# A change to a kernel

A Trainium2 kernel in raw Bass. Each change is traced through the code before it is run; then its result is given, and at the end why.

## The inputs

From the reference program:

~~~python
D_MODEL = 1024
BATCH = 1
SEQ = 256
DEPTH = 2
D_FF = 2816
CHUNK = 128
A_GROUPS = 8
A_GROUP_DIM = 128
A_WIDTH = A_GROUPS * A_GROUP_DIM
B_HEAD_DIM = 64
B_WIDTH = D_MODEL
B_HEADS = B_WIDTH // B_HEAD_DIM
DECAY_LORA = 64
AAA_LORA = 64
MV_LORA = 32
GATE_WIDTH = 2 * D_MODEL
SHIFT_WIDTH_FIRST = 3 * B_WIDTH + DECAY_LORA + AAA_LORA
SHIFT_WIDTH_REST = SHIFT_WIDTH_FIRST + MV_LORA
IN_WIDTH_FIRST = GATE_WIDTH + 2 * A_WIDTH + SHIFT_WIDTH_FIRST
IN_WIDTH_REST = GATE_WIDTH + 2 * A_WIDTH + SHIFT_WIDTH_REST
NORM_EPS = 1e-6
LN_EPS = 1e-5
GN_EPS = 64e-5
_first_inputs = first_inputs
_narrow_inputs = first_inputs
GRID_W = 64
CTX_LEN = 256
N_MIXERS = 3
HEAD_DIM = 64
ROPE_BASE = 10000.0
ROPE_PAIRS_PER_AXIS = HEAD_DIM // 4
Q_BLOCK = 128
NEG_INF = -1e30
DIFF_HEADS = D_MODEL // (2 * HEAD_DIM)
NA_HEADS = D_MODEL // HEAD_DIM
NA_KH_MAX = 8
NA_KW = 16
SWA_HEADS = D_MODEL // HEAD_DIM
SWA_KV_HEADS = SWA_HEADS // 4
SWA_WINDOW = 128
CONV_W = 3
def setup_inputs(seed=0):
    out = dict(first_inputs(seed))
    for name, value in second_inputs(seed + 1).items():
        if name != "x":
            out[name + "_2"] = value
    return out
def setup_inputs(seed=0):
    import zlib
    import numpy as np
    out = dict(_drawn_inputs(seed))
    spreads = {}
    factors = {'ada_b_2': 2.918,
     'norm_mix_2': 5.543,
     'ffn_conv_b_2': 7.887,
     'a_subln_2': 5.155,
     'b_rpb_2': 4.207}
    for name, (base, spread) in spreads.items():
        noise = np.random.default_rng([zlib.crc32(name.encode()), seed]).standard_normal(out[name].shape)
        drawn = base * np.exp(spread * noise) if base else spread * noise
        out[name] = __import__('jax').numpy.asarray(drawn.astype(out[name].dtype))
    for name, factor in factors.items():
        out[name] = (out[name] * factor).astype(out[name].dtype)
    return out
~~~

## The kernel

This version passes the check below. Parts that the changes do not touch are left out, as marked.

~~~python
from contextlib import ExitStack, contextmanager
import numpy as np
import concourse.bass as bass
from concourse import mybir
F32 = mybir.dt.float32
F32R = mybir.dt.float32r
ACT = mybir.ActivationFunctionType
ALU = mybir.AluOpType
AX = mybir.AxisListType
P = 128
D = 1024
T = 256
NT = T // P
# ... lines 14 to 16 left out
LORA = 64
MV = 32
CHUNK = 64
HEADS = 16
HD = 64
SHIFT = (3 * D + 2 * LORA, 3 * D + 2 * LORA + MV)
UNIT = 2048
RAW, SPLIT = 2, 4
# ... lines 25 to 37 left out
def constants():
    a = np.arange(P)
    row, col = a[:, None], a[None, :]
# ... lines 41 to 63 left out
    ar = (t // 64).astype(np.float32)[:, None] * inv
# ... lines 65 to 72 left out
V_W0, V_A0, V_KK, V_KA, V_RK, V_GNG, V_GNB, V_LNG, V_LNB, V_V0 = range(10)
V_FINAL, V_OUT = 20, 21
NVEC = V_OUT + 1
# ... lines 76 to 79 left out
NCOL = G_SUB + 1
def stream_plan():
    plan, at = {}, 0
# ... lines 83 to 95 left out
PLAN, NUNITS = stream_plan()
PB_END = [PLAN[f"gate_a{l}"][0] for l in range(2)]
# ... lines 98 to 100 left out
Q_PART, K_PART, V_PART = range(3)
# ... lines 102 to 112 left out
class Counts:
    def __init__(self, eng, sems):
        self.eng, self.sems = eng, sems
        self.base, self.local, self.i, self.per = {}, {}, None, {}
    def next(self, view, k=1):
        if self.i is None:
            self.base[view] = self.base.get(view, 0) + k
            return self.base[view]
        self.local[view] = self.local.get(view, 0) + k
        return self.i * self.per[view] + (self.base.get(view, 0) + self.local[view])
    @contextmanager
    def loop(self, n, per):
        with self.eng.Fori(0, n) as i:
            self.i, self.per, self.local = i, per, {}
            yield i
            assert self.local == per, (self.local, per)
# ... lines 129 to 135 stand in the diff
        top = nc.sbuf_base
        base = (top + 63) // 64 * 64
        place = {"at": base}
        def sb(name, shape, dt=F32, at=None):
            size = 4 * int(np.prod(shape[1:]))
            if at is None:
                at = place["at"]
                place["at"] += (size + 31) // 32 * 32
# ... lines 144 to 149 stand in the diff
        ADW = sb("ADW", [P, ADA_SLOTS, UNIT], at=ring)
        X = sb("X", [P, NT, D])
        HA_hi, HA_lo = sb("HA_hi", [P, KT, T], F32R), sb("HA_lo", [P, KT, T], F32R)
        K_ = sb("K_", [P, NCONST])
        COL = sb("COL", [P, NCOL])
        SS = sb("SS", [P, 32])
        RS = sb("RS", [P, 32])
        ST = sb("ST", [P, 64])
        RN = ST[:, 60:62]
        BN = sb("BN", [P, NT, HEADS])
        GAM = sb("GAM", [P, 32])
        MODC = sb("MODC", [P, 2, 4, KT, 2])
        MODS = sb("MODS", [P, 2, 2, KT, 2])
        CB = sb("CB", [P, KT, 32])
        GT = sb("GT", [P, 2, 2, 2, KT])
        arena = place["at"]
        KB = 1024
        def ar(name, kib, shape, dt=F32):
            return sb(name, shape, dt, at=arena + int(kib * KB))
# ... lines 169 to 171 left out
        BC = ar("BC", 64, [P, 2, D])
        TF = ar("TF", 72, [P, 2, 512])
        HB_hi, HB_lo = ar("HB_hi", 78, [P, KT, T], F32R), ar("HB_lo", 86, [P, KT, T], F32R)
        R, K, V = ar("R", 0, [P, NT, D]), ar("K", 8, [P, NT, D]), ar("V", 16, [P, NT, D])
        KK, AA = ar("KK", 24, [P, NT, D]), ar("AA", 32, [P, NT, D])
# ... lines 177 to 189 stand in the diff
        LG = ar("LG", 72, [P, 8, 256])
        XX, TM = ar("XX", 40, [P, 8, 2, CHUNK]), ar("TM", 44, [P, 8, CHUNK])
        PM, U = ar("PM", 46, [P, 2, 4, CHUNK]), ar("U", 48, [P, 2, 4, CHUNK])
# ... lines 193 to 198 left out
        QTX, QTC = ar("QTX", 8, [P, KT, T]), ar("QTC", 16, [P, KT, T])
# ... lines 200 to 203 left out
        SC = ar("SC", 0, [P, 2, 2, 512])
# ... lines 205 to 220 left out
        MM = ctx.enter_context(nc.psum_tensor("MM", [P, 2, 512], F32))
        M = [MM[:, i, :] for i in range(2)]
        A4 = [ACC[0][:, 0, :], ACC[0][:, 1, :], ACC[1][:, 0, :], ACC[1][:, 1, :]]
# ... lines 224 to 236 stand in the diff
                 "s_zero", "wst_land", "va_ready", "gelu_ready", "gate_ready", "const_land", "x_land",
                 "ctx_land", "cc_land", "cc_ready", "mod_stored", "lam_ready", "lam_exp",
                 "lam_land", "q_ready", "sc_ready", "max_ready", "prob_ready", "mix_ready", "at_ready",
# ... lines 240 to 242 left out
        sem = {n: ctx.enter_context(nc.semaphore(n)) for n in names}
        block = ctx.enter_context(nc.Block())
        def row(v):
            return vecs[v:v + 1, :].broadcast_to([P, D])
        def whole(t):
            return t[:, :, :].rearrange("p t n -> p (t n)")
        def heads(t):
            return t[:, :, :].rearrange("p t (h d) -> p (t h) d", d=HD)
        def shifted(l, n):
            if n == 0:
                return LOR[:, :, 0:SHIFT[l] - 3 * D], SHIFT[l] - 3 * D, 3 * D
            half = (n - 1) % 2
            return (R, K, V)[(n - 1) // 2][:, :, 512 * half:512 * half + 512], 512, 512 * (n - 1)
# ... lines 256 to 260 left out
        def place(n, at=0):
# ... lines 262 to 285 left out
        def _(eng):
            for u in range(RAW):
                eng.dma_start(raw[:, u, :], wstream[u]).then_inc(sem[f"land{u}"], 16)
            def stream(a, b):
                for u in range(a, a + a % RAW):
                    eng.wait_ge(sem["lo_ready"], u + 1 - RAW)
                    eng.dma_start(raw[:, u % RAW, :], wstream[u]).then_inc(sem[f"land{u % RAW}"], 16)
                with eng.Fori((a + 1) // RAW, b // RAW) as i:
                    for s in range(RAW):
                        eng.wait_ge(sem["lo_ready"], i * RAW + (s + 1 - RAW))
                        eng.dma_start(raw[:, s, :], wstream[bass.ds(i * RAW + s, 1), :, :]
                                      .rearrange("a p n -> p (a n)")).then_inc(sem[f"land{s}"], 16)
                for u in range(b // RAW * RAW, b):
                    eng.wait_ge(sem["lo_ready"], u + 1 - RAW)
                    eng.dma_start(raw[:, u % RAW, :], wstream[u]).then_inc(sem[f"land{u % RAW}"], 16)
            def modulation(l):
                for n in range(ADA_UNITS):
                    if n < ADA_SLOTS:
                        eng.wait_ge(sem["unit_done"], PB_END[l] - SPLIT + n // 2 + 1)
                    else:
                        eng.wait_ge(sem["ada_used"], ADA_UNITS * l + n + 1 - ADA_SLOTS)
                    eng.dma_start(ADW[:, ada_slot(l, n), :], wada[ADA_UNITS * l + n]) \
# ... lines 308 to 316 stand in the diff
        @block.tensor
        def _(pe):
            c = Counts(pe, sem)
            def phase():
                pe.drain().then_inc(sem["phase_done"], 1)
                pe.wait_ge(sem["phase_done"], c.next("phase_done", 4))
# ... lines 323 to 325 left out
            def unit_wide(h_hi, h_lo, part, width=512, tiles=NT, mid=None):
                pe.wait_ge(sem["lo_ready"], c.next("lo_ready"))
# ... lines 328 to 340 left out
            def block_wide(h_hi, h_lo, fresh=False, between=None, **k):
                pe.wait_ge(sem[f"acc_free{st['b'] % 2}"], c.next(f"acc_free{st['b'] % 2}"))
# ... lines 343 to 360 left out
            def down(mid=None):
                for n in range(2):
                    pe.wait_ge(sem[f"acc_free{(st['b'] + n) % 2}"], c.next(f"acc_free{(st['b'] + n) % 2}"))
                for j in range(FT // 2 - 2):
                    pe.wait_ge(sem["feat_ready"], c.next("feat_ready"))
                    pe.wait_ge(sem["lo_ready"], c.next("lo_ready"))
# ... lines 367 to 371 left out
                for j in (FT // 2 - 2, FT // 2 - 1):
                    pe.wait_ge(sem["feat_ready"], c.next("feat_ready"))
                    pe.wait_ge(sem["lo_ready"], c.next("lo_ready"))
# ... lines 375 to 394 left out
            def features(src, wait):
# ... lines 396 to 410 left out
            def row_rates(s, first=False):
# ... lines 412 to 415 left out
                last.then_inc(sem["rb_ready"], 1)
# ... lines 417 to 442 left out
            def mixer(l):
# ... lines 444 to 446 left out
                pe.wait_ge(sem["lora_tanh"], c.next("lora_tanh"))
# ... lines 448 to 451 left out
                if l:
                    for t in range(NT):
                        last = pe.transpose(bank[0:MV, T + P * t:T + P * t + P], LOR[:, t, P:P + MV], ident())
                last.then_inc(sem["tp_ready"], 1)
                st["tp"] += 1
# ... lines 457 to 463 stand in the diff
                        for n in range(2):
                            last = mm(ACC[st["b"] % 2][:, n, :], LORT[:, part, P * t:P * t + P],
                                      w[:, 512 * n:512 * n + 512], start=True, stop=True)
                        last.then_inc(sem["acc_ready"], 1)
                        st["b"] += 1
                def sums(t, tri):
                    if tri == C_TRIX:
                        pe.wait_ge(sem["sig_ready"], c.next("sig_ready"))
                    pe.wait_ge(sem[f"acc_free{st['b'] % 2}"], c.next(f"acc_free{st['b'] % 2}"))
                    for n in range(2):
                        last = mm(ACC[st["b"] % 2][:, n, :], K_[:, tri:tri + P], T1[:, t, 512 * n:512 * n + 512],
# ... lines 475 to 488 stand in the diff
                sums(1, C_TRIX)
                for t in range(NT):
                    for q in range(KT):
                        last = mm(M[0][:, 4 * q + 2 * t:4 * q + 2 * t + 2], T1[:, t, P * q:P * q + P],
                                  K_[:, C_CHUNK:C_CHUNK + 2], start=True, stop=True)
                last.then_inc(sem["gam_ready"], 1)
                mod_units(l, 6, 8)
# ... lines 496 to 503 left out
                if l:
                    pe.transpose(M[0][0:CHUNK, 0:P], GT[:, :, :, :, :].rearrange("p l w s k -> p (l w s k)"),
                                 ident()).then_inc(sem["gt_ready"], 1)
# ... lines 507 to 510 left out
                for t in range(NT):
                    pe.wait_ge(sem[f"acc_free{st['b'] % 2}"], c.next(f"acc_free{st['b'] % 2}"))
# ... lines 513 to 515 left out
                    last.then_inc(sem["acc_ready"], 1)
# ... lines 517 to 528 left out
            def mod_units(l, a, b):
                for n in range(a, b):
                    group, k = divmod(n, 8)
                    bank = MOD_BANK[group]
                    pe.wait_ge(sem[f"ada_land{n % ADA_SLOTS}"], c.next(f"ada_land{n % ADA_SLOTS}", 16))
                    for j in range(4):
                        last = mm(bank[32 * j:32 * j + 32, :], CB[:, k, :],
                                  ADW[:, ada_slot(l, n), 512 * j:512 * j + 512], start=k == 0, stop=k == 7)
                    last.then_inc(sem["ada_used"], 1)
            def mod_sums(l, group):
                pe.wait_ge(sem["ada_copied"], 3 * l + group + 1)
# ... lines 540 to 544 left out
                last.then_inc(sem["ada_sum"], 1)
            def wkv_parallel(l, g, t):
# ... lines 547 to 572 left out
                for h in range(2):
                    pe.wait_ge(sem["xt_ready"], c.next("xt_ready"))
                    for n in range(4):
                        for tok in CHUNKS:
                            last = mm(TP[h][tok, CHUNK * n:CHUNK * n + CHUNK], XX[tok, 4 * h + n, 1, :],
# ... lines 578 to 583 stand in the diff
                            mm((M, Y_)[a][n % 2][side(ch, n), place(n)], LG[tok, n, P + CHUNK * a:P + CHUNK * a + CHUNK],
                               V[tok, t, head(g, n)], start=n < 2, stop=False)
                for j in range(1, 6):
# ... lines 587 to 778 left out
        class Side:
# ... lines 780 to 793 left out
            def pair(self):
                self.b += 1
                return ACC[(self.b - 1) % 2]
# ... lines 797 to 799 left out
            def acc_free(self):
                return sem[f"acc_free{(self.b - 1) % 2}"]
# ... lines 802 to 814 left out
        def _(act):
            e = Side(act)
            c = e.c
            def phase():
                act.drain().then_inc(sem["phase_done"], 1)
                act.wait_ge(sem["phase_done"], c.next("phase_done", 4))
# ... lines 821 to 826 left out
                    act.activation(w_hi[:, s, :], unit, ACT.Copy).then_inc(sem["hi_ready"], 1)
# ... lines 828 to 832 left out
                last.then_inc(sem["ss_ready"], 1)
                root(2)
            def root(n, dst=None, at=0):
                act.wait_ge(sem["rs_pre"], c.next("rs_pre"))
# ... lines 837 to 849 left out
                last.then_inc(sem["ss_ready"], 1)
# ... lines 851 to 858 left out
                last.then_inc(sem["ss_ready"], 1)
# ... lines 860 to 909 left out
            def evacuate(dst, name, func=ACT.Identity, width=512, ahead=2):
# ... lines 911 to 915 left out
                act.drain().then_inc(e.acc_free(), 1)
                split(ahead)
            def cols(t, j):
                return t[:, :, 512 * j:512 * j + 512]
            def mod_copy(l, group):
                act.wait_ge(sem["ada_used"], ADA_UNITS * l + 8 * group + 8)
                act.activation(ADAS[:, group % 2, :], MOD_BANK[group][:, :], ACT.Copy).then_inc(sem["ada_copied"], 1)
            def wkv(l, n):
# ... lines 924 to 933 left out
                for j in range(1, 6):
# ... lines 935 to 943 left out
                    if n >= 2 and j in (2, 3):
                        act.wait_ge(sem["ada_used"], ADA_UNITS * l + 16 + 4 * (n - 2) + 2 * (j - 1))
# ... lines 946 to 952 left out
            def mixer(l):
# ... lines 954 to 957 left out
                if l == 0:
# ... lines 959 to 963 left out
                    act.activation(CB[:, :, :].rearrange("p k (s n) -> p k s n", s=2),
                                   CC[:, :].rearrange("p (k s) -> p k s", s=2).unsqueeze(3).broadcast_to([P, KT, 2, 16]),
                                   ACT.Copy).then_inc(sem["cc_ready"], 1)
                evacuate(cols(R, 1), "p_ready")
                act.wait_ge(sem["mix_done"], c.next("mix_done"))
                act.activation(LOR[:, :, 0:LORA], LOR[:, :, 0:LORA], ACT.Tanh).then_inc(sem["lora_tanh"], 1)
# ... lines 970 to 975 stand in the diff
                    last = act.activation(LORT[rows, part, :], bank[rows, 0:T], ACT.Copy)
                if l:
                    last = act.activation(LORT[0:MV, 2, :], bank[0:MV, T:2 * T], ACT.Copy)
                last.then_inc(sem["lora_tr"], 1)
# ... lines 980 to 994 stand in the diff
                        act.wait_ge(sem["acc_ready"], c.next("acc_ready"))
                        acc = e.pair()
                        for sign in signs:
                            if n >= 2:
                                act.wait_ge(sem["exp_used"], c.next("exp_used"))
                            act.activation(EX[:, n % 2, :], acc[:, :, :].rearrange("p t n -> p (t n)"), ACT.Exp,
                                           scale=sign).then_inc(sem["exp_ready"], 1)
                            n += 1
                        act.drain().then_inc(e.acc_free(), 1)
# ... lines 1004 to 1037 left out
            def project(l):
# ... lines 1039 to 1046 left out
                for j, (s, part, half) in enumerate(projections(l)):
                    if part == V_PART:
# ... lines 1049 to 1051 left out
                        act.drain().then_inc(e.acc_free(), 1)
# ... lines 1053 to 1066 left out
            def take_turned(s, part, groups):
                for g in groups:
                    act.wait_ge(sem["tp_ready"], c.next("tp_ready"))
                    bank = e.bank()
                    dst = (QTC if s else QTX)[:, 2 * g:2 * g + 2, :] if part == Q_PART else \
# ... lines 1072 to 1086 left out
            def exps(n, nk, biased):
                st0 = 8 * (n % 2)
                for hb in range(2):
                    if biased or hb == 0:
                        act.wait_ge(sem["max_ready"], c.next("max_ready"))
                    src = SC[:, n % 2, hb, :] if biased else A4[2 * (n % 2) + hb][:, 0:nk * P]
# ... lines 1093 to 1104 left out
                        act.drain().then_inc(sem["ss_ready"], 1)
# ... lines 1106 to 1158 left out
            def conv_ffn(l, s):
# ... lines 1160 to 1165 left out
                    act.wait_ge(sem["cw_land"], c.next("cw_land", 16))
                def up(b):
                    act.wait_ge(sem["unit_done"], e.reached())
                    acc = e.pair()
                    act.activation(US[:, b % 2, :, :], acc[:, :, :], ACT.Copy).then_inc(sem["u_copy"], 1)
                    act.drain().then_inc(e.acc_free(), 1)
# ... lines 1172 to 1184 left out
                def hidden(b, dst):
                    act.wait_ge(sem["hv_ready"], c.next("hv_ready"))
                    act.activation(dst, HV[:, b % 2, :, :], ACT.Copy).then_inc(sem["hi_feat"], 1)
# ... lines 1188 to 1231 left out
        def _(dve):
            e = Side(dve)
            c = e.c
            def phase():
                dve.drain().then_inc(sem["phase_done"], 1)
                dve.wait_ge(sem["phase_done"], c.next("phase_done", 4))
            def split(n):
                for _ in range(min(n, NUNITS - e.u)):
                    (unit, _), s = arrival(e.u), e.u % SPLIT
                    dve.wait_ge(sem["hi_ready"], c.next("hi_ready"))
                    dve.tensor_tensor(w_lo[:, s, :], unit, w_hi[:, s, :].bitcast(F32),
                                      ALU.subtract).then_inc(sem["lo_ready"], 1)
                    e.u += 1
            tt, ts, stt = dve.tensor_tensor, dve.tensor_scalar, dve.scalar_tensor_tensor
            vec = {"n": 0}
            def vector():
                s = vec["n"] % 2
# ... lines 1249 to 1254 stand in the diff
                return v.unsqueeze(1).broadcast_to([P, NT, D])
            def per_head(v, n, d):
                return v.unsqueeze(2).broadcast_to([P, n, d])
            def rates(n, width=1.0, eps=0.0, floor=None, at=0):
                rs, ss = RS[:, at:at + n], SS[:, at:at + n]
                if floor is None:
                    ts(rs, ss, 1.0 / width, eps, ALU.mult, ALU.add)
                else:
                    ts(rs, ss, floor, None, ALU.max)
                dve.drain()
                dve.reciprocal(rs, rs).then_inc(sem["rs_pre"], 1)
            def feature_lo(dst, dst_hi, gain=None):
# ... lines 1267 to 1269 left out
                if gain is None:
                    tt(dst, bank, dst_hi.bitcast(F32), ALU.subtract).then_inc(sem["feat_ready"], 1)
                else:
                    stt(dst, bank, gain, dst_hi.bitcast(F32), ALU.mult, ALU.subtract).then_inc(sem["feat_ready"], 1)
# ... lines 1274 to 1300 left out
            def raw_features(gain, residual=None):
# ... lines 1302 to 1307 left out
                dve.wait_ge(sem["ss_ready"], c.next("ss_ready"))
                rates(2, D, NORM_EPS)
                dve.wait_ge(sem["rs_ready"], c.next("rs_ready"))
            def swiglu(gain, residual=None, last=False):
# ... lines 1312 to 1314 left out
                def hidden(b):
# ... lines 1316 to 1322 left out
                    dve.drain().then_inc(e.acc_free(), 1)
# ... lines 1324 to 1345 left out
            def ffn_residual(n):
# ... lines 1347 to 1352 left out
                stt(x, acc[:, :, :], 0.5, x, ALU.mult, ALU.add).then_inc(e.acc_free(), 1)
                dve.drain().then_inc(sem["x_half"], 1)
            def mixer_residual(n):
                x = cols(X, n)
                dve.wait_ge(sem["unit_done"], e.reached())
                acc = e.pair()
                tt(x, acc[:, :, :], x, ALU.add).then_inc(e.acc_free(), 1)
                dve.drain().then_inc(sem["x_half"], 1)
                if n == 0:
                    split(2)
# ... lines 1363 to 1408 stand in the diff
                    dve.wait_ge(sem["exp_ready"], c.next("exp_ready"))
                    n += 1
                    return EX[:, (n - 1) % 2, :]
                for t in range(NT):
# ... lines 1413 to 1418 stand in the diff
                    w = factor()
                    tt(AA[:, t, :], AA[:, t, :], w, ALU.mult)
# ... lines 1421 to 1435 stand in the diff
                dve.wait_ge(sem["ada_sum"], 3 * l + group + 1)
                sums = (M[1] if group == 0 else MOD_BANK[group])[:, 32 * group:32 * group + 32] \
                    .rearrange("p (f j s) -> p f j s", f=4, j=4)
                for m in (2 * group, 2 * group + 1):
                    at = G_ADA + 48 * l + 8 * m
                    bias = COL[:, at:at + 8].rearrange("p (a f) -> p f a", f=4).unsqueeze(3).broadcast_to([P, 4, 2, 2])
                    if m in (2, 5):
                        dst = GT[:, l, m // 3, :, :].rearrange("p s (a f) -> p f a s", f=4)
                    else:
                        dst = MODC[:, l, (0, 1, None, 2, 3)[m], :, :].rearrange("p (a f) s -> p f a s", f=4)
                    tt(dst, sums[:, :, 2 * (m % 2):2 * (m % 2) + 2, :], bias, ALU.add)
                dve.drain()
                if group != 1:
                    w = group // 2
                    gain = (G_NMIX, G_NFFN)[w] + 8 * l
# ... lines 1451 to 1456 stand in the diff
                    dve.drain().then_inc(sem["s_zero"], 1)
                for h in range(2):
# ... lines 1459 to 1494 left out
            def group_norm():
# ... lines 1496 to 1512 left out
                dve.drain().then_inc(sem["bc_free"], 1)
                pass_block()
                v = vector()
                tt(R[:, :, :], R[:, :, :], both(v), ALU.add)
                dve.drain().then_inc(sem["bc_free"], 1)
                dve.wait_ge(sem["bonus_ready"], c.next("bonus_ready"))
                tt(whole(R), whole(R), whole(SQ), ALU.add)
                dve.drain().then_inc(sem["gn_done"], 1)
# ... lines 1521 to 1527 stand in the diff
                    if n < 5:
# ... lines 1529 to 1546 stand in the diff
                mod_columns(l, 0)
                phase()
                for g in range(2):
# ... lines 1550 to 1553 left out
                phase()
                group_norm()
                if l:
                    dve.wait_ge(sem["gt_ready"], c.next("gt_ready"))
                    dve.tensor_copy(GTT[:, :], M[0][0:CHUNK, 0:P]).then_inc(sem["gt_copied"], 1)
# ... lines 1559 to 1570 left out
                dve.wait_ge(sem["ss_ready"], c.next("ss_ready"))
# ... lines 1572 to 1577 left out
                dve.drain().then_inc(sem["bc_free"], 1)
                v = vector()
                tt(VA[:, :, :], VA[:, :, :], both(v), ALU.add)
                dve.drain().then_inc(sem["bc_free"], 1)
# ... lines 1582 to 1585 left out
                for t in range(NT):
                    dve.wait_ge(sem["acc_ready"], c.next("acc_ready"))
# ... lines 1588 to 1590 left out
                    dve.drain().then_inc(e.acc_free(), 1)
# ... lines 1592 to 1597 left out
                for j in range(2):
                    dve.wait_ge(sem["unit_done"], e.reached())
                    acc = e.pair()
                    tt(cols(MERG, j), acc[:, :, :], cols(GATE_B, j), ALU.mult).then_inc(e.acc_free(), 1)
# ... lines 1602 to 1604 left out
                for j in range(2):
                    dve.wait_ge(sem["unit_done"], e.reached())
                    acc = e.pair()
                    tt(cols(SQ, j), acc[:, :, :], cols(GATE_A, j), ALU.mult).then_inc(e.acc_free(), 1)
# ... lines 1609 to 1618 left out
                dve.wait_ge(sem["ss_ready"], c.next("ss_ready"))
# ... lines 1620 to 1624 left out
                dve.wait_ge(sem["ss_ready"], c.next("ss_ready"))
# ... lines 1626 to 1633 left out
                    dve.wait_ge(sem["rb_ready"], c.next("rb_ready"))
# ... lines 1635 to 1648 left out
            def rotate(acc, j):
                for t in range(NT):
                    src = acc[:, t, :]
# ... lines 1652 to 1715 left out
                    dve.wait_ge(sem["ss_ready"], c.next("ss_ready"))
# ... lines 1717 to 1756 left out
                    dve.drain().then_inc(sem["bc_free"], 1)
# ... lines 1758 to 1762 left out
            def attend():
                def peak(n):
                    st0 = 8 * (n % 2)
                    for hb in range(2):
                        dve.wait_ge(sem["sc_ready"], c.next("sc_ready"))
                        src = A4[2 * (n % 2) + hb]
# ... lines 1769 to 1799 left out
                dve.drain().then_inc(sem["bc_free"], 1)
# ... lines 1801 to 1814 left out
            def conv_ffn(l, s, src):
# ... lines 1816 to 1873 left out
                dve.drain().then_inc(sem["bc_free"], 1)
# ... lines 1875 to 1891 left out
            dve.drain().then_inc(sem["bc_free"], 1)
            dve.wait_ge(sem["rope_land"], c.next("rope_land", 16))
# ... lines 1894 to 1908 left out
        def _(pool):
            c = Counts(pool, sem)
            def phase():
                pool.drain().then_inc(sem["phase_done"], 1)
                pool.wait_ge(sem["phase_done"], c.next("phase_done", 4))
            n_vec = {"n": 0}
            def vector(src):
                s = n_vec["n"] % 2
                n_vec["n"] += 1
# ... lines 1918 to 1923 stand in the diff
                    dst = PREV[:, n % 2, :, 0:w]
                    pool.wait_ge(sem["p_ready"], c.next("p_ready"))
                    if n >= 2:
                        pool.wait_ge(sem["mix_done"], 7 * l + n - 1)
                    pool.dma_start(dst[1:113], src[0:112]).then_inc(sem[f"shift{n % 2}"], 16)
                    pool.dma_start(dst[113:128], src[112:127]).then_inc(sem[f"shift{n % 2}"], 16)
# ... lines 1930 to 1964 stand in the diff
                pool.tensor_tensor(heads(SQ), heads(V), BN[:, :, :].rearrange("p t h -> p (t h)").unsqueeze(2)
                                   .broadcast_to([P, 32, HD]), ALU.mult).then_inc(sem["bonus_ready"], 1)
                vector(row(10 * l + V_LNG))
                vector(row(10 * l + V_LNB))
                if l:
                    pool.wait_ge(sem["gt_copied"], c.next("gt_copied"))
# ... lines 1971 to 1979 left out
            def attend_pair():
# ... lines 1981 to 1983 left out
                pool.dma_start(CW[:, :, :], convw[0]).then_inc(sem["cw_land"], 16)
# ... lines 1985 to 1995 left out
            pool.dma_start(X[:, :, :], x_in.rearrange("a (t p) d -> p (a t) d", p=P)).then_inc(sem["x_land"], 16)
            pool.dma_start(K_[:, :], consts).then_inc(sem["const_land"], 16)
            pool.dma_start(COL[:, :], cols).then_inc(sem["const_land"], 16)
            pool.dma_start(LAMB[:, :, :], lam).then_inc(sem["lam_land"], 16)
            pool.dma_start(CC_IN[:, :], cc).then_inc(sem["cc_land"], 16)
# ... lines 2001 to 2004 left out
            pool.dma_start(XC[:, :, :], ctx_in.rearrange("a (t p) d -> p (a t) d", p=P)).then_inc(sem["ctx_land"], 16)
            pool.dma_start(ROPE[:, :, :, :], rope).then_inc(sem["rope_land"], 16)
# ... lines 2007 to 2012 left out
            pool.dma_start(CW[:, :, :], convw[1]).then_inc(sem["cw_land"], 16)
# ... lines 2014 to 2027 left out
def _stream(i):
# ... lines 2029 to 2038 left out
    qkv, up, down = i["a_wqkv_2"][0], _units(_paired(i["ffn_up_2"][0])), _units_down(i["ffn_down_2"][0])
# ... lines 2040 to 2050 left out
def kernel(**inputs):
# ... lines 2052 to 2054 left out
    vecs = np.zeros((NVEC, D), np.float32)
    cols = np.zeros((P, NCOL), np.float32)
    for l in range(2):
# ... lines 2058 to 2060 left out
        for at, name in ((G_FFN1, "ffn1_norm"), (G_MIX, "mix_norm"), (G_FFN2, "ffn2_norm"), (G_NMIX, "norm_mix_2"),
                         (G_NFFN, "norm_ffn_2")):
            cols[:, at + 8 * l:at + 8 * l + 8] = _by_feature(i[name][l])
        cols[:, G_BS + 8 * l:G_BS + 8 * l + 8] = i["sgu_b_s"][l].T
    cols[:, G_SUB] = i["a_subln_2"][0]
    vecs[V_V0] = i["rwkv_v0"][0]
    vecs[V_FINAL], vecs[V_OUT] = i["final_norm"], i["norm_out_2"]
    for l in range(2):
# ... lines 2069 to 2080 stand in the diff
        "cc": np.stack([i["c_2"][0], i["c_ctx_2"]]).reshape(2, KT, P).transpose(2, 1, 0).reshape(P, 2 * KT),
        "lam": i["a_lambda_2"],
        "toe": i["b_rpb_2"][0][:, 4:11][:, :, near].reshape(HEADS // 2, 2, 7, 64, 64).transpose(0, 3, 1, 2, 4), "rope": rope_constants(),
# ... lines 2084 to 2087 left out
    for name, a in arrays.items():
        arrays[name] = a = np.ascontiguousarray(a)
        args[name] = nc.dram_tensor(name, a.shape, mybir.dt.from_np(a.dtype), kind="ExternalInput").ap()
    args["lam"] = args["lam"].broadcast_to([P, 4, HD])
    args["out"] = nc.dram_tensor("out", (1, T, D), F32, kind="ExternalOutput").ap()
    args["mod_scr"] = nc.dram_tensor("mod_scr", (2, 2, 2, D), F32, kind="Internal").ap()
    args["vfirst_scr"] = nc.dram_tensor("vfirst_scr", (P, NT, D), F32, kind="Internal").ap()
# ... lines 2095 to 2097 left out
~~~

## The check

Each version is built for the chip and then run in the instruction-level simulator with its race detector on. The run must end, and the outputs must be finite and agree with the reference within bounds. A version can fail by a data race, a semaphore race, a deadlock, NaN or inf, wrong values, a read of memory that it has not written, or a refusal by the build. The simulator fills memory that was never written with NaN and refuses most reads of bytes that still belong to an earlier tile.

## Change 1, to the kernel above

~~~diff
--- before.py
+++ after.py
@@ -129,7 +129,7 @@
             self.i = None
         for view, k in per.items():
             self.base[view] = self.base.get(view, 0) + n * k
-def build(nc, wstream, wada, vecs, cols, consts, x_in, ctx_in, mus, lora_wa, lora_v, wst, convw, cc, lam,
+def build(nc, wstream, wada, vecs, cols, consts, x_in, ctx_in, mus, lora, lort, wst, convw, cc, lam,
           toe, rope, window, out, mod_scr, vfirst_scr):
     ctx = ExitStack()
     with ctx:
@@ -144,6 +144,7 @@
             assert at + size <= nc.sbuf_usable_end, (name, at + size)
             return nc.alloc_sbuf_tensor_at(name, list(shape), dt, offset=at)
         raw = sb("raw", [P, RAW, UNIT])
+        VSIG, VF = (sb(n, [P, NT, D], at=base + 4 * UNIT * k) for k, n in enumerate(("VSIG", "VF")))
         ring = place["at"]
         w_hi = sb("w_hi", [P, SPLIT, UNIT], F32R)
         w_lo = sb("w_lo", [P, SPLIT, UNIT], F32R)
@@ -177,13 +178,13 @@
         T1, T2 = ar("T1", 40, [P, NT, D]), ar("T2", 48, [P, NT, D])
         LOR = ar("LOR", 48, [P, NT, 160])
         LORT = ar("LORT", 50, [P, 3, T])
-        W2A2, V2 = ar("W2A2", 56, [P, D]), ar("V2", 60, [P, D])
+        WA = ar("WA", 56, [P, 2, D])
         MU = ar("MU", 72, [P, SHIFT[1]])
         PREV = ar("PREV", 85, [P, 2, NT, 512])
         DIF = ar("DIF", 40, [P, NT, 512])
-        VF = ar("VF", 72, [P, NT, D])
         ADAS = ar("ADAS", 89, [P, 2, 512])
-        A0, EX = ar("A0", 60, [P, D]), ar("EX", 56, [P, 2, D])
+        EX = ar("EX", 56, [P, 2, D])
+        BP = ar("BP", 72, [P, NT, D])
         GTT = ar("GTT", 77, [CHUNK, P])
         CC_IN, CC = ar("CC_IN", 93, [P, 2 * KT]), ar("CC", 93.5, [P, 2 * KT])
         ABT = ar("ABT", 64, [P, 4, 4, P])
@@ -224,13 +225,13 @@
         MOD_BANK = (TP[0], A4[0], A4[1])
         Y_ = A4[2:4]
         names = ["land0", "land1", "ada_land0", "ada_land1", "ada_land2", "ada_land3",
-                 "ada_land4", "ada_land5", "ada_land6", "ada_land7", "ada_used", "ada_copied", "ada_sum", "gt_ready", "gt_copied", "bc0", "bc1", "a0_land", "hi_ready", "lo_ready",
+                 "ada_land4", "ada_land5", "ada_land6", "ada_land7", "ada_used", "ada_copied", "ada_sum", "gt_ready", "gt_copied", "bc0", "bc1", "kk_ready", "k_ready", "kk_summed", "bp_ready", "v_ready", "hi_ready", "lo_ready",
                  "unit_done", "acc_ready", "acc_free0", "acc_free1", "tp_ready", "tp_free0", "tp_free1",
                  "tf_ready", "hi_feat", "feat_ready", "xn_ready", "ss_ready", "rs_ready", "sil_ready",
                  "hid_ready", "bc_free", "phase_done", "p_ready", "mix_done", "shift0", "shift1", "zero_ready",
-                 "mu_land", "lora_tanh", "lora_tr", "pre_ready", "sig_ready", "vsig_ready", "asig_ready",
+                 "mu_land", "lora_tanh", "lora_tr", "sig_ready", "vsig_ready", "asig_ready",
                  "gn_done", "r_done", "bonus_ready", "merge_done", "res_ready", "x_half", "diag_ready", "norm_ready",
-                 "rb_ready", "rs_pre", "v_final", "cw_land", "rope_land", "exp_ready",
+                 "rb_ready", "rs_pre", "cw_land", "rope_land", "exp_ready",
                  "exp_used", "param_land", "v_stored", "vf_land", "gam_ready", "turned_ready", "abt_ready",
                  "gram_ready", "lg_ready", "xt_ready", "t_ready", "tm_ready", "u_ready", "x_ready", "pp_ready",
                  "pm_even", "pm_odd", "uu_ready", "u_copied", "s_ready", "y_ready", "s_done", "y_done",
@@ -308,9 +309,10 @@
                         .then_inc(sem[f"ada_land{n % ADA_SLOTS}"], 16)
             stream(RAW, PB_END[0] + RAW)
             modulation(0)
-            stream(PB_END[0] + RAW, PB_END[1] + RAW)
+            stream(PB_END[0] + RAW, PB_END[1])
             modulation(1)
-            stream(PB_END[1] + RAW, NUNITS)
+            eng.wait_ge(sem["v_ready"], 1)
+            stream(PB_END[1], NUNITS)
             eng.wait_ge(sem["out_ready"], 1)
             eng.dma_start(out.rearrange("a (t p) d -> p (a t) d", p=P), XN[:, :, :]).then_inc(sem["out_land"], 16)
             eng.wait_ge(sem["out_land"], 16)
@@ -457,7 +459,7 @@
                 for j in range(3):
                     block_wide(HA_hi, HA_lo)
                 pe.wait_ge(sem["lora_tr"], c.next("lora_tr"))
-                pe.wait_ge(sem["param_land"], c.next("param_land", 16 * (1 + l)))
+                pe.wait_ge(sem["param_land"], c.next("param_land", 32))
                 def up(w, part):
                     for t in range(NT):
                         pe.wait_ge(sem[f"acc_free{st['b'] % 2}"], c.next(f"acc_free{st['b'] % 2}"))
@@ -475,14 +477,13 @@
                                   start=True, stop=True)
                     last.then_inc(sem["acc_ready"], 1)
                     st["b"] += 1
+                up(WA[:, 0, :], 0)
                 if l:
-                    up(V2, 2)
-                up(W2A2, 0)
+                    up(WA[:, 1, :], 2)
+                up(WA[:, 1, :], 1)
                 if l == 0:
                     pe.wait_ge(sem["cc_ready"], c.next("cc_ready"))
-                mod_units(l, 0, 2)
-                up(W2A2, 1)
-                mod_units(l, 2, 4)
+                mod_units(l, 0, 4)
                 sums(0, C_TRIX)
                 sums(0, C_TRI)
                 mod_units(l, 4, 6)
@@ -578,6 +579,8 @@
                                       K_[tok, C_ID64:C_ID64 + CHUNK], start=True, stop=True)
                     last.then_inc(sem["u_ready"], 1)
                 pe.wait_ge(sem["lg_ready"], c.next("lg_ready"))
+                if l and (g, t) == (0, 0):
+                    pe.wait_ge(sem["v_ready"], c.next("v_ready"))
                 for a in range(2):
                     for n in range(8):
                         for ch, tok in enumerate(CHUNKS):
@@ -970,6 +973,7 @@
                 c.next("mix_done", 6)
                 evacuate(cols(K, 0), "p_ready")
                 act.wait_ge(sem["tp_ready"], c.next("tp_ready"))
+                act.wait_ge(sem["param_land"], c.next("param_land", 32))
                 bank = e.bank()
                 for part in range(2):
                     rows = slice(LORA * part, LORA * part + LORA)
@@ -980,15 +984,24 @@
                 act.drain().then_inc(e.tp_free(), 1)
                 evacuate(cols(K, 1), "p_ready")
                 evacuate(cols(V, 0), "p_ready", ahead=0)
+                act.wait_ge(sem["kk_ready"], c.next("kk_ready"))
+                act.activation(whole(AA), whole(KK), ACT.Square).then_inc(sem["ss_ready"], 1)
                 evacuate(cols(V, 1), "p_ready", ahead=0)
+                def sigmoid(dst, name):
+                    for t in range(NT):
+                        act.wait_ge(sem["acc_ready"], c.next("acc_ready"))
+                        acc = e.pair()
+                        act.activation(dst[:, t, :], acc[:, :, :].rearrange("p t n -> p (t n)"), ACT.Sigmoid) \
+                            .then_inc(sem[name], 1)
+                        act.drain().then_inc(e.acc_free(), 1)
+                act.wait_ge(sem["mix_done"], 7 * l + 6)
+                sigmoid(T1, "sig_ready")
+                if l:
+                    act.wait_ge(sem["lo_ready"], PB_END[l])
+                    sigmoid(VSIG, "vsig_ready")
+                act.wait_ge(sem["kk_summed"], c.next("kk_summed"))
+                sigmoid(AA, "asig_ready")
                 root(32)
-                act.wait_ge(sem["mix_done"], 7 * l + 6)
-                for src, name in ([(AA, "vsig_ready")] if l else []) + [(T1, "sig_ready"), (AA, "asig_ready")]:
-                    for t in range(NT):
-                        act.wait_ge(sem["pre_ready"], c.next("pre_ready"))
-                        act.activation(src[:, t, :], src[:, t, :], ACT.Sigmoid).then_inc(sem[name], 1)
-                        c.next("acc_ready")
-                        e.b += 1
                 n = 0
                 for t in range(NT):
                     for signs in ((1.0,), (1.0, -1.0)):
@@ -1249,6 +1262,9 @@
                 vec["n"] += 1
                 dve.wait_ge(sem[f"bc{s}"], c.next(f"bc{s}", 16))
                 return BC[:, s, :]
+            def skip_vector():
+                c.next(f"bc{vec['n'] % 2}", 16)
+                vec["n"] += 1
             def cols(t, j):
                 return t[:, :, 512 * j:512 * j + 512]
             def both(v):
@@ -1363,46 +1379,24 @@
             def to_feat(v):
                 return v.rearrange("p t n -> p (t n)")
             def prepare(l):
-                def add_rows(dst, v):
-                    for t in range(NT):
-                        dve.wait_ge(sem["acc_ready"], c.next("acc_ready"))
-                        acc = e.pair()
-                        tt(dst[:, t, :], to_feat(acc[:, :, :]), v, ALU.add).then_inc(sem["pre_ready"], 1)
-                        dve.drain().then_inc(e.acc_free(), 1)
-                    dve.drain()
-                if l:
-                    add_rows(AA, vector())
-                    dve.drain().then_inc(sem["bc_free"], 1)
-                else:
-                    dve.drain().then_inc(sem["v_final"], 1)
-                add_rows(T1, vector())
-                dve.drain().then_inc(sem["bc_free"], 1)
-                if l:
-                    dve.wait_ge(sem["vf_land"], c.next("vf_land", 16))
-                    dve.wait_ge(sem["vsig_ready"], c.next("vsig_ready", 2))
-                    tt(whole(VF), whole(VF), whole(V), ALU.subtract)
-                    dve.drain()
-                    tt(whole(VF), whole(VF), whole(AA), ALU.mult)
-                    dve.drain()
-                    tt(whole(V), whole(V), whole(VF), ALU.add)
-                dve.wait_ge(sem["a0_land"], c.next("a0_land", 16))
-                add_rows(AA, A0[:, :])
+                for _ in range(4 + 2 * l):
+                    c.next("acc_ready")
+                    e.b += 1
+                dve.tensor_reduce(SS[:, :], heads(AA), AX.X, ALU.add)
+                dve.drain().then_inc(sem["kk_summed"], 1)
+                rates(32, floor=1e-24)
                 v = vector()
                 dve.wait_ge(sem["asig_ready"], c.next("asig_ready", 2))
                 stt(T2[:, :, :], AA[:, :, :], -1.0, both(v), ALU.add, ALU.mult)
                 dve.drain().then_inc(sem["bc_free"], 1)
-                stt(whole(K), whole(T2), 1.0, whole(K), ALU.add, ALU.mult)
+                stt(whole(K), whole(T2), 1.0, whole(K), ALU.add, ALU.mult).then_inc(sem["k_ready"], 1)
                 dve.wait_ge(sem["rs_ready"], c.next("rs_ready"))
                 tt(heads(KK), heads(KK), per_head(RS[:, :], 32, HD), ALU.mult)
-                v = vector()
                 dve.drain()
-                tt(T2[:, :, :], R[:, :, :], both(v), ALU.mult)
-                dve.drain().then_inc(sem["bc_free"], 1)
                 tt(whole(AA), whole(AA), whole(KK), ALU.mult)
-                tt(whole(T2), whole(T2), whole(K), ALU.mult)
                 dve.drain()
-                dve.tensor_reduce(BN[:, :, :].rearrange("p t h -> p (t h)"), heads(T2), AX.X, ALU.add)
-                dve.drain()
+                shift_mix(l, 6)
+                skip_vector()
                 n = 0
                 def factor():
                     nonlocal n
@@ -1413,6 +1407,8 @@
                     w = factor()
                     stt(KK[:, t, :], KK[:, t, :], -1.0, w, ALU.mult, ALU.mult).then_inc(sem["exp_used"], 1)
                     w = factor()
+                    if t == 0:
+                        dve.wait_ge(sem["bp_ready"], c.next("bp_ready"))
                     last = tt(R[:, t, :], R[:, t, :], w, ALU.mult)
                     if t == 0:
                         last.then_inc(sem["exp_used"], 1)
@@ -1421,15 +1417,20 @@
                     last = tt(K[:, t, :], K[:, t, :], w, ALU.mult)
                     if t == 0:
                         last.then_inc(sem["exp_used"], 1)
+            def shift_mix(l, n):
+                p_, w, mu = shifted(l, n)
+                prev, dif = PREV[:, n % 2, :, 0:w], PREV[:, 1, :, :] if n == 6 else DIF[:, :, 0:w]
+                dve.wait_ge(sem[f"shift{n % 2}"], c.next(f"shift{n % 2}", 48))
+                tt(dif, prev, p_, ALU.subtract)
+                dve.drain()
+                tt(dif, dif, MU[:, mu:mu + w].unsqueeze(1).broadcast_to([P, NT, w]), ALU.mult)
+                dve.drain()
+                tt(p_, p_, dif, ALU.add)
+                dve.drain().then_inc(sem["mix_done"], 1)
             def unit_keys():
                 v = vector()
-                tt(KK[:, :, :], K[:, :, :], both(v), ALU.mult)
+                tt(KK[:, :, :], K[:, :, :], both(v), ALU.mult).then_inc(sem["kk_ready"], 1)
                 dve.drain().then_inc(sem["bc_free"], 1)
-                tt(whole(AA), whole(KK), whole(KK), ALU.mult)
-                dve.drain()
-                dve.tensor_reduce(SS[:, :], heads(AA), AX.X, ALU.add)
-                dve.drain()
-                rates(32, floor=1e-24)
             def mask(col, n, width=P):
                 return K_[:, col:col + width].unsqueeze(1).broadcast_to([P, n, width])
             def mod_columns(l, group):
@@ -1451,6 +1452,8 @@
                     stt(MODS[:, l, w, :, :], MODC[:, l, 2 * w + 1, :, :], 1.0, per_head(COL[:, gain:gain + 8], KT, 2),
                         ALU.add, ALU.mult)
             def wkv(g, t):
+                if (g, t) == (0, 0):
+                    dve.tensor_reduce(BN[:, :, :].rearrange("p t h -> p (t h)"), heads(BP), AX.X, ALU.add)
                 if t == 0:
                     dve.drain()
                     dve.memset(S[:, :, :], 0.0)
@@ -1521,7 +1524,6 @@
                 dve.drain().then_inc(sem["r_done"], 1)
             def mixer(l):
                 raw_features(G_MIX + 8 * l, ffn_residual)
-                dve.memset(LORT[:, :, :], 0.0)
                 dve.wait_ge(sem["mu_land"], c.next("mu_land", 16))
                 for n in range(7):
                     e.skip(2, 1)
@@ -1529,18 +1531,12 @@
                         split(2)
                     if l == 0 and n == 2:
                         lam_factor()
-                    if n == 6:
+                    if n == 5:
                         unit_keys()
-                    p_, w, mu = shifted(l, n)
-                    prev, dif = PREV[:, n % 2, :, 0:w], DIF[:, :, 0:w]
-                    dve.wait_ge(sem[f"shift{n % 2}"], c.next(f"shift{n % 2}", 48))
-                    tt(dif, prev, p_, ALU.subtract)
-                    dve.drain()
-                    tt(dif, dif, MU[:, mu:mu + w].unsqueeze(1).broadcast_to([P, NT, w]), ALU.mult)
-                    dve.drain()
-                    tt(p_, p_, dif, ALU.add)
-                    dve.drain().then_inc(sem["mix_done"], 1)
+                    if n < 6:
+                        shift_mix(l, n)
                 e.skip_turns(1)
+                dve.wait_ge(sem["ss_ready"], c.next("ss_ready"))
                 prepare(l)
                 e.b += 4
                 c.next("acc_ready", 4)
@@ -1918,6 +1914,7 @@
                 if n_vec["n"] > 2:
                     pool.wait_ge(sem["bc_free"], c.next("bc_free"))
                 pool.dma_start(BC[:, s, :], src).then_inc(sem[f"bc{s}"], 16)
+                return s, c.next(f"bc{s}", 16)
             def shifts(l):
                 for n in range(7):
                     src, w, _ = shifted(l, n)
@@ -1930,35 +1927,44 @@
                     pool.dma_start(dst[0:1, 1, :], src[127:128, 0, :]).then_inc(sem[f"shift{n % 2}"], 16)
             def mixer(l):
                 pool.wait_ge(sem["feat_ready"], 46 * l + 15 + 4)
-                pool.wait_ge(sem["ss_ready"], 4 * l + 2)
+                pool.wait_ge(sem["ss_ready"], 5 * l + 2)
                 pool.memset(PREV[0:1, :, 0, :], 0.0).then_inc(sem["zero_ready"], 1)
                 pool.wait_ge(sem["zero_ready"], c.next("zero_ready"))
                 pool.dma_start(MU[:, 0:SHIFT[l]], mus[l:l + 1, 0:SHIFT[l]].broadcast_to([P, SHIFT[l]])) \
                     .then_inc(sem["mu_land"], 16)
-                pool.dma_start(W2A2[:, :], lora_wa[l]).then_inc(sem["param_land"], 16)
+                pool.dma_start(LORT[:, :, :], lort).then_inc(sem["param_land"], 16)
+                pool.dma_start(WA[:, :, :], lora[l]).then_inc(sem["param_land"], 16)
+                vector(row(10 * l + V_KK))
+                vector(row(10 * l + V_KA))
+                shifts(l)
+                s, landed = vector(row(10 * l + V_RK))
                 if l:
-                    pool.dma_start(V2[:, :], lora_v).then_inc(sem["param_land"], 16)
-                for v in [V_KK] + ([V_V0] if l else [V_W0]):
-                    vector(row(v if v == V_V0 else 10 * l + v))
-                if not l:
-                    pool.dma_start(A0[:, :], row(10 * l + V_A0)).then_inc(sem["a0_land"], 16)
-                shifts(l)
-                if l:
-                    vector(row(10 * l + V_W0))
+                    pool.wait_ge(sem["lo_ready"], PB_END[l])
+                    pool.dma_start(VF[:, :, :], vfirst_scr).then_inc(sem["vf_land"], 16)
+                pool.wait_ge(sem["mix_done"], 7 * l + 5)
+                pool.wait_ge(sem[f"bc{s}"], landed)
+                pool.tensor_tensor(BP[:, :, :], R[:, :, :], BC[:, s, :].unsqueeze(1).broadcast_to([P, NT, D]), ALU.mult) \
+                    .then_inc(sem["bc_free"], 1)
+                pool.drain()
+                pool.wait_ge(sem["k_ready"], c.next("k_ready"))
+                pool.tensor_tensor(whole(BP), whole(BP), whole(K), ALU.mult).then_inc(sem["bp_ready"], 1)
                 pool.wait_ge(sem["mix_done"], c.next("mix_done", 7))
                 if l:
-                    pool.dma_start(VF[:, :, :], vfirst_scr).then_inc(sem["vf_land"], 16)
-                    pool.wait_ge(sem["pre_ready"], 6)
-                    pool.dma_start(A0[:, :], row(10 * l + V_A0)).then_inc(sem["a0_land"], 16)
-                for v in (V_KA, V_RK):
-                    vector(row(10 * l + v))
-                if not l:
-                    pool.wait_ge(sem["v_final"], c.next("v_final"))
+                    pool.drain().then_inc(sem["phase_done"], 1)
+                    c.next("phase_done", 4)
+                    pool.wait_ge(sem["vf_land"], c.next("vf_land", 16))
+                    pool.tensor_tensor(whole(VF), whole(VF), whole(V), ALU.subtract)
+                    pool.drain()
+                    pool.wait_ge(sem["vsig_ready"], c.next("vsig_ready", 2))
+                    pool.tensor_tensor(whole(VF), whole(VF), whole(VSIG), ALU.mult)
+                    pool.drain()
+                    pool.tensor_tensor(whole(V), whole(V), whole(VF), ALU.add).then_inc(sem["v_ready"], 1)
+                else:
                     pool.dma_start(vfirst_scr, V[:, :, :]).then_inc(sem["v_stored"], 16)
+                    phase()
+                phase()
                 if not l:
                     pool.wait_ge(sem["v_stored"], c.next("v_stored", 16))
-                phase()
-                phase()
                 pool.dma_start(WST[:, :, :], wst[l]).then_inc(sem["wst_land"], 16)
                 vector(row(10 * l + V_GNG))
                 vector(row(10 * l + V_GNB))
@@ -2069,12 +2075,18 @@
         cols[:, G_ADA + 48 * l:G_ADA + 48 * l + 48] = _by_feature(i["ada_b_2"][l])
     mus = np.zeros((2, SHIFT[1]), np.float32)
     mus[0, :SHIFT[0]], mus[1] = i["mu_first"], i["mu_rest"][0]
+    lora, lort = np.zeros((2, P, 2, D), np.float32), np.zeros((P, 3, T), np.float32)
+    for l in range(2):
+        lora[l, 0:LORA, 0], lora[l, LORA, 0] = i["rwkv_w2"][l], i["rwkv_w0"][l]
+        lora[l, LORA:P, 1], lora[l, MV, 1] = i["rwkv_a2"][l], i["rwkv_a0"][l]
+    lora[1, 0:MV, 1], lora[1, MV + 1, 1] = i["rwkv_v2"][0], i["rwkv_v0"][0]
+    lort[LORA, 0] = lort[MV, 1] = lort[MV + 1, 2] = 1.0
     col = np.arange(64)
     near = np.clip(col[None, :] - col[:, None], -15, 15) + 15
     arrays = {
         "wstream": _stream(i), "wada": np.concatenate([_units_wide(i["ada_w_2"][l]) for l in range(2)]), "vecs": vecs, "cols": cols, "consts": constants(),
         "x_in": i["x"], "ctx_in": i["ctx_2"], "mus": mus,
-        "lora_wa": np.concatenate([i["rwkv_w2"], i["rwkv_a2"]], axis=1), "lora_v": np.pad(i["rwkv_v2"][0], ((0, P - MV), (0, 0))),
+        "lora": lora, "lort": lort,
         "wst": i["sgu_w_s"].transpose(0, 3, 1, 2),
         "convw": np.stack([np.stack([_by_feature(i["ffn_conv_2"][l, t]) for t in range(3)]
                                     + [_by_feature(i["ffn_conv_b_2"][l])], axis=1) for l in range(2)]),
~~~

### Trace

1. Hunks in order.
- Arguments: `lora, lort` replace the two old LoRA arrays.
- `VSIG`, `VF` are placed over `raw` slots 0 and 1.
- `WA` 56-64 KiB, `EX` 56-64, `BP` 72-80; `A0` and `VF`@72 go.
- Names: `kk_ready`, `k_ready`, `kk_summed`, `bp_ready`, `v_ready` are added; `a0_land`, `pre_ready`, `v_final` go.
- Weight stream stops at `PB_END[1]` and waits for `v_ready`.
- PE: `param_land` +32, order of `up`, merged `mod_units(l, 0, 4)`, a wait on `v_ready`.
- ACT: wait on `param_land`, Square into `AA`, sigmoids straight from PSUM.
- DVE: `skip_vector`, `shift_mix`, new `prepare`, early `unit_keys`, `BN` reduce moved to `wkv`, `LORT` memset removed.
- Pool: `LORT`/`WA` DMAs, `BP` products, the layer-1 V blend, altered `phase_done` handling.
- Host: bias rows in `lora` and `lort`.

2. Bytes of the overlay. `raw` is 2 x 2048 x 4 = 16384 bytes at `base`; `VSIG` and `VF` are 8192 each at `base` and `base + 8192`. Does a weight unit still sit there? ACT waits `lo_ready` >= `PB_END[l]` before `VSIG`, and Pool waits the same before the `VF` DMA. The stream loads nothing from `PB_END[1]` on until `v_ready`, which rides on the last add reading `VF`; `VSIG` was read before a `pool.drain()`. Closed.

3. Could the `v_ready` wait in the stream hang? `v_ready` needs `mix_done`, `vsig_ready` and `vf_land`, all fed by units below `PB_END[1]`. `modulation(1)` precedes that wait, and its late units are used inside `wkv`; PE's own `v_ready` wait does not depend on a later unit. No cycle appears.

4. Host rows. Part 0: rows 0-63 carry the w LoRA, row 64 is 1 and meets `rwkv_w0`. Part 1: rows 64-127 carry a, row 32 is 1 and meets `rwkv_a0`; rows 0-31 and 33 are zero, so v2 and v0 add nothing. Part 2: rows 0-31 carry v, row 33 is 1 and meets `rwkv_v0`; row 32 is zero. ACT copies overwrite only rows 0-63, 64-127 and 0-31 of their parts, after `param_land` 32 (64 in layer 1), the total of both DMAs. Values agree.

5. PE and ACT order. PE issues `up` for parts 0, 2 (layer 1), 1; ACT takes `T1`, `VSIG`, `AA`. Each takes two accumulators, so DVE's skip of `4 + 2 * l` counts (4, then 6) matches 2 x 2 and 3 x 2. `T1` at 40-48 covers `DIF` at 40-44: ACT waits `mix_done` 7l+6, and mix 6 uses `PREV[:, 1]`. Closed.

6. `PREV[:, 1]` is 89-93, the same bytes as `ADAS`. Can `mod_copy` write there early? It needs eight `ada_used`; units 6 and 7 follow `sums(1, C_TRIX)`, which needs an accumulator freed by the exp loop, so `mod_copy` cannot precede that loop. Its third exp waits for `exp_used`, which DVE raises after `shift_mix(l, 6)`. Closed.

7. `BP` overlaps `MU` elements 0-2047. Pool waits for `mix_done` 7l+5, so mixes 0 to 4 are done; mix 4 reads 1536-2047, mix 5 2048-2559, mix 6 2560-3071. The boundary is exactly 80 KiB. `K` is read after `k_ready`; DVE writes `R` and later `K` only after `bp_ready`. `BN` is reduced before the explicit drain in `wkv(0, 0)`. `LG` shares 72-80, and its writer is left out, so nothing is claimed about it.

8. Key norm. `unit_keys` at n == 5 follows mix 4, so both K halves are mixed. ACT waits `kk_ready`, squares into `AA` and raises `ss_ready`; DVE waits, reduces, drains into `kk_summed`, and only then does ACT overwrite `AA`. The Pool count `5 * l + 2` adds the one new `ss_ready` per layer. V half 0 is evacuated before the `kk_ready` wait, and `kk_ready` needs neither V half, so no cycle.

9. `bc_free` now rises from two engines: KK and KA by DVE, RK by Pool. Can the GNG load, which in layer 0 waits for 2, pass on KK plus RK while KA is still read? Pool has passed `k_ready`, which DVE raises after its drain for KA. Both increments are ordered before that wait. RK's own load waits for 1, which only KK can give. `skip_vector` keeps DVE's slot and count in step. Closed.

10. `phase_done`, layer 0: DMA issue, then `phase()` and `phase()`, each raising by 1 and waiting for a further 4. No engine raises its second count before all four first counts are in.

11. `phase_done`, layer 1, with B as the value before. Pool does `pool.drain().then_inc(sem["phase_done"], 1)` and `c.next("phase_done", 4)`, without any wait. It then runs subtract, multiply and add, raises `v_ready`, and enters the common `phase()`, whose drain raises `phase_done` again. PE, ACT and DVE wait for B+4 at their first phase.

12. Is Pool's second increment ordered after the other three first increments? Between Pool's two increments its waits are `vf_land` and `vsig_ready`; before them it met `mix_done` 7. DVE raises that in `shift_mix(l, 6)`, before the whole factor loop and `mod_columns(l, 0)`, which precede DVE's first phase. `vsig_ready` comes from ACT before its exponentials. Nothing makes Pool wait for PE, ACT or DVE to arrive. PE's new `v_ready` wait orders V for PE, not Pool's second barrier count.

13. Concrete schedule: Pool gives B+1, finishes the blend and gives B+2; PE and ACT arrive, B+4. Both pass while DVE may still be multiplying `R`, `K`, `AA` by factors that the next phase reads. So B+4 can be met by Pool's second increment in place of DVE's first. The Trainium skill says that engines are independent processors that synchronise only through semaphores, so relative speed does not close this. Pool's three passes over 2048 elements may in fact be the slower side, in which case values come out right, but the wait remains ambiguous.

14. Remaining places. `WA` is read by PE before `EX` is written, through `acc_ready`. `T2` overwrites `LORT` only after `asig_ready` 2, past the last `up`. Pool's new operands are all SBUF, as its lack of PSUM access requires. `vfirst_scr` is complete by `v_stored` before layer 1 loads it.

15. Weighing: layout, values and the other new semaphores hold. The one fault is the layer-1 barrier, where Pool raises `phase_done` twice with no wait between, so the first barrier can be met by different sets of increments. That ambiguity exists on every schedule, even if the actual timing hides the damage. The forecast is a semaphore race on `phase_done`.

Verdict before the run: it fails with a semaphore race (chance of passing: 30 in 100).

### Result

The version failed with a semaphore race.

~~~text
SemaphoreRace: Pool (I-20140) increments semaphore 140:phase_done from 12 to 13 and is not ordered after Activation (I-13932)'s wait for it >= 12, which can be met by PE (I-5526) (incremented it to 11), DVE (I-17325) (incremented it to 12) and also by DVE (I-17325) (incremented it to 12) and this update: on hardware the wait may pass after either.
~~~

## Trying a fix

Steps 11 to 13 found this. With B = 8, the wait for 12 is Activation's (I-13932); PE (I-5526) gives 11, DVE (I-17325) gives 12, and Pool's second increment (I-20140), 12 to 13, follows no wait. Pool needs the wait for 12 before it, placed after the blend.

~~~diff
--- before.py
+++ after.py
@@ -1952,5 +1952,4 @@
                 if l:
                     pool.drain().then_inc(sem["phase_done"], 1)
-                    c.next("phase_done", 4)
                     pool.wait_ge(sem["vf_land"], c.next("vf_land", 16))
                     pool.tensor_tensor(whole(VF), whole(VF), whole(V), ALU.subtract)
@@ -1960,4 +1959,5 @@
                     pool.drain()
                     pool.tensor_tensor(whole(V), whole(V), whole(VF), ALU.add).then_inc(sem["v_ready"], 1)
+                    pool.wait_ge(sem["phase_done"], c.next("phase_done", 4))
                 else:
                     pool.dma_start(vfirst_scr, V[:, :, :]).then_inc(sem["v_stored"], 16)
~~~

Pool's increment for the second barrier now follows all four first increments, so 12 names one set. Targets stay 12 and 16. The new wait stands behind the add that raises `v_ready`, so PE and the weight stream are not held by it, and no cycle shows. The remaining risk is a second fault, likely in left-out lines such as the writer of `LG` over `BP`. That is the smaller weight. Chance of passing: 84 in 100.

The patched version passed the check.

The pass confirms that a Pool wait between its two increments closes the race, and bears on the simulator alone, as the patched version was not run on a chip. It is a cure: the blend still runs before the wait, so the overlap stays. By the printed lines a full `phase()` before the blend would give the same order, but gives that overlap up; it was not run. The cause's "follows no wait" is too wide: waits on `vf_land` and `vsig_ready` stand between, but none on `phase_done`.

## Why change 1 failed

The message rests on this rule: an increment that a wait does not count but that could help meet it must be ordered after that wait, or after the increments that the wait counted. Before the change Pool's two `phase()` calls in layer 1 each waited for the full count, which gave the second increment that order.

A chip is exposed too: the Trainium skill's architecture page says engines run in parallel and synchronise only through semaphores. Whether Pool actually overtakes PE or DVE there is not run.

The trace in hindsight. Steps 11 and 12 decided it, and both hold. The message's second set keeps DVE and leaves out PE; the printed waits leave step 13's schedule, with DVE late, open as well. The simulated run had Pool's second increment after DVE's first, as step 13 allowed. Step 7 left the writer of `LG` open; the patched version has the same `BP` placement and passed, which answers it for the simulator only. Steps 3 and 6 lean partly on left-out lines for the later modulation units and for where `mod_copy` is called.

To carry over. When a change lets one engine signal a counted barrier early and defers or drops its wait, check that this engine's next increment of the same semaphore is still ordered after the other engines' waits for that count, or after the increments that those waits counted. A wait of its own for the full count gives that order, and so does a path through other semaphores; without either, the increment can stand in for a late engine's.
